# A change to a kernel

A Trainium2 kernel in raw Bass. Each change is traced through the code before it is run; then its result is given, and at the end why.

## The inputs

From the reference program:

~~~python
D_MODEL = 1024
BATCH = 1
SEQ = 512
DEPTH = 1
N_MIXERS = 2
D_RNN = 1280
LRU_BLOCKS = 16
LRU_BLOCK_W = D_RNN // LRU_BLOCKS
CONV_W = 4
LRU_C = 8.0
N_HEADS = 16
N_KV_HEADS = 4
HEAD_DIM = 64
GROUP = N_HEADS // N_KV_HEADS
WINDOW = 128
ATT_BLOCK = WINDOW
Q_DIM = N_HEADS * HEAD_DIM
KV_DIM = N_KV_HEADS * HEAD_DIM
QKV_DIM = Q_DIM + 2 * KV_DIM
N_GROUPS = 4
EXPERTS_PER_GROUP = 8
N_EXPERTS = N_GROUPS * EXPERTS_PER_GROUP
TOP_K = 2
D_EXPERT = 512
MOE_BLOCK = 128
ALPHA = (2 * DEPTH) ** 0.25
BETA = (8 * DEPTH) ** -0.25
LN_EPS = 1e-5
N_REC_LAYERS = (DEPTH + N_MIXERS - 1) // N_MIXERS
N_ATT_LAYERS = DEPTH // N_MIXERS
DEPTH_2 = 2
FOURIER_WIDTH = 512
FOURIER_GROUP = FOURIER_WIDTH // N_GROUPS
CONV_WIDTH = 512
CONV_K = 3
POOL_WIDTH = 512
POOL_GROUP = POOL_WIDTH // N_GROUPS
POOL_WINDOWS = (2, 4, 8, 16)
OUT_GROUP = D_MODEL // N_GROUPS
N_BRANCHES = 3
D_FF = 2816
EPS = 1e-6
OFF_F = 0
OFF_B = OFF_F + FOURIER_WIDTH
OFF_C = OFF_B + CONV_WIDTH
def setup_inputs(seed=0):
    out = dict(first_inputs(seed))
    for name, value in second_inputs(seed + 1).items():
        if name != "x":
            out[name + "_2"] = value
    return out
def setup_inputs(seed=0):
    import zlib
    import numpy as np
    out = dict(_drawn_inputs(seed))
    spreads = {}
    factors = {'rec_b_r': 25.311,
     'rec_b_i': 22.874,
     'moe_b_group': 5.355,
     'moe_b_expert': 4.321,
     'g_ffn1_2': 4.136,
     'pool_scale_2': 22.042,
     'g_ffn2_2': 34.131,
     'g_final_2': 22.911,
     'g_mix_2': 3.591}
    for name, (base, spread) in spreads.items():
        noise = np.random.default_rng([zlib.crc32(name.encode()), seed]).standard_normal(out[name].shape)
        drawn = base * np.exp(spread * noise) if base else spread * noise
        out[name] = __import__('jax').numpy.asarray(drawn.astype(out[name].dtype))
    for name, factor in factors.items():
        out[name] = (out[name] * factor).astype(out[name].dtype)
    return out
~~~

## The kernel

This version passes the check below. Parts that the changes do not touch are left out, as marked.

~~~python
from contextlib import ExitStack
import concourse.bass as bass
from concourse import mybir
F32 = mybir.dt.float32
F32R = mybir.dt.float32r
BF16 = mybir.dt.bfloat16
U32 = mybir.dt.uint32
ALU = mybir.AluOpType
ACT = mybir.ActivationFunctionType
AX_X = mybir.AxisListType.X
P = 128
T = 512
D = 1024
# ... lines 14 to 22 left out
NE = NG * EPG
FE = 512
# ... lines 25 to 32 left out
FIRST = P // 2
NPAIR = NE // 2
EXTRA = 2 * T // (FIRST + 1)
FULL = -(-(T - FIRST) // P)
NBLK = NPAIR + EXTRA
# ... lines 38 to 146 left out
    owner, total, slot, landed, before = {}, [0] * NRAW + [16] * 4 + [0] * (NMORE + NLATE - 4), [], [], []
# ... lines 148 to 166 left out
def bank_table():
# ... lines 168 to 182 left out
        for half in range(2):
# ... lines 184 to 186 left out
        for half in range(2):
# ... lines 188 to 190 left out
    for half in range(2):
        use(("xt", 0, half), "xlo", half + 1)
    for n in range(NPAIR + 1):
        for h in range(2):
            if n < NPAIR:
                use(("up", n, h, 0), "sil", 2 * n + h + 1)
                use(("up", n, h, 1), "hd", 2 * n + h + 1)
                if h == 1 and n + 1 < NPAIR:
                    for half in range(2):
                        use(("xt", n + 1, half), "xlo", 2 * n + half + 3)
            if n >= 1:
                use(("dn", n - 1, h, 0), "yea", 2 * n - 1 + h)
                use(("dn", n - 1, h, 1), "yev", 2 * n - 1 + h)
        if n == 0:
            use("gates", "lgc", 5, (turn[0] + 2) % RING)
        if n < NPAIR:
# ... lines 207 to 209 left out
    for l in range(LAYERS):
        for i in (2 * l, 2 * l + 1):
            for j in range(UP):
# ... lines 213 to 217 left out
                if j == 0:
                    use(("stat", 3 * l + 2 * (i % 2)), "rs1", 3 * l + 2 * (i % 2) + 1, 7)
                for m in range(2):
                    use(("Z", n, m), "c12", 2 * n + 1 + m, 2 + m)
                if 2 <= j < 2 * CHUNKS:
                    for pos in range(4 * (j % 2), 4 * (j % 2) + 4):
                        use(("dn2", i, j // 2 - 1, pos), "res", res_count(i, 8 * (j // 2 - 1) + pos), (4, 5, 6, 7)[pos % 4])
            for pos in range(DT):
                use(("dn2", i, CHUNKS - 1, pos), "res", res_count(i, 8 * (CHUNKS - 1) + pos), (6, 7, 2, 3)[pos % 4])
            if i % 2 == 0:
                turn[0] = 5
                for c in range(4):
                    use(("F", l, c), "fu", 4 * l + c + 1)
                    if c == 1:
                        use(("stat", 3 * l + 1), "rs1", 3 * l + 2, 7)
                for what in ("c0", "dft_c", "c1", "p0", "c2", "dft_s", "p1", "c3", "p2", "p3"):
# ... lines 234 to 244 left out
                    else:
                        use(("Pp", l, int(what[1])), "pu", 4 * l + int(what[1]) + 1)
# ... lines 247 to 251 left out
                for pos in range(DT):
                    use(("wo", l, pos), "res", 88 * l + 40 + pos + 1)
    use(("stat", 6), "rs1", 7, 7)
    for g in range(2 * TT):
        use(("row", g), "fin_p" if g % 2 else "fin_a", g // 2 + 1, (0, 1, 4, 5, 6, 2, 3, 7)[g])
    place, last = {}, {}
    for key, b, name, count in uses:
        place[key] = (b, last.get(b))
        last[b] = (name, count)
# ... lines 261 to 267 stand in the diff
    with ExitStack() as ctx:
        def sb(name, shape, dt=F32, into=None):
            return (into or ctx).enter_context(nc.sbuf_tensor(name, shape, dt))
        s = {name: ctx.enter_context(nc.semaphore("s_" + name)) for name in SIGNALS}
        s_raw = [ctx.enter_context(nc.semaphore(f"s_raw{i}")) for i in range(NRAW + NMORE + NLATE)]
        s_xt = s_raw[NRAW:NRAW + 4]
        s_y = [ctx.enter_context(nc.semaphore(f"s_y{i}")) for i in range(4)]
        s_gather = [ctx.enter_context(nc.semaphore(f"s_gather{i}")) for i in range(3)]
        s_sum = [ctx.enter_context(nc.semaphore(f"s_sum{i}")) for i in range(4)]
        bank = [ctx.enter_context(nc.psum_tensor(f"bank{i}", [P, 512], F32)) for i in range(8)]
# ... lines 278 to 284 left out
        with ExitStack() as first:
            x_tok = sb("x_tok", [P, TT, D], into=first)
# ... lines 287 to 300 left out
            with ExitStack() as moe:
# ... lines 302 to 317 left out
                gidx = sb("gidx", [P, NBLK], U32, moe)
                gtab = sb("gtab", [P, NBLK], into=moe)
# ... lines 320 to 323 left out
                sil = sb("sil", [P, 2, FE], into=moe)
                hd = sb("hd", [P, 2, FE], into=moe)
                hT_hi = sb("hT_hi", [P, 2, FE], F32R, moe)
                hT_lo = sb("hT_lo", [P, 2, FE], F32R, moe)
                with ExitStack():
                    with ExitStack() as router:
                        x1T = sb("x1T", [P, DT, T], into=router)
                    with ExitStack() as branch_only:
                        o_raw = sb("o_raw", [P, W], into=branch_only)
# ... lines 333 to 339 stand in the diff
                        grest = sb("grest", [P, 2, 2 * TT], into=branch_only)
                        other = sb("other", [P, 2], into=branch_only)
                        hidx = sb("hidx", [P, 2, NPAIR], U32, branch_only)
                        numg = sb("numg", [P, 2 * TT, 3, NBLK], BF16, branch_only)
        sb("pad_g", [P, 16])
        g_hi = sb("g_hi", [P, 8, T], F32R)
        g_lo = sb("g_lo", [P, 8, T], F32R)
# ... lines 347 to 388 left out
        x1_dram = nc.dram_tensor("x1_rows", (T, D), F32, kind="Internal").ap()
        r_dram = nc.dram_tensor("r_rows", (T, D), F32, kind="Internal").ap()
# ... lines 391 to 393 left out
        def par(name, k=0):
# ... lines 395 to 397 left out
        slot, landed, before = slot_table(loads)
# ... lines 399 to 405 left out
        def bank_of(key):
            return bank[bank_place[key][0]]
# ... lines 408 to 443 left out
        ADDED = 2 * NPAIR
# ... lines 445 to 476 left out
        def sync_program(e):
            def load(k):
# ... lines 479 to 482 left out
                elif slot[k] == NRAW:
                    e.wait_ge(s["ri"], 2 * RT)
# ... lines 485 to 497 left out
        def tensor_program(e):
# ... lines 499 to 527 left out
            def recur(j):
# ... lines 529 to 531 left out
                for m, name in enumerate("ri"):
# ... lines 533 to 538 left out
                    f.then_inc(s["ri"], 1)
# ... lines 540 to 546 left out
            for k in range(RT):
# ... lines 548 to 550 left out
                for tt in range(TT):
                    for half in range(2):
                        f = mm3(outs[2 * tt + half][:, :], x_hi[:, y, tt * P:(tt + 1) * P], x_lo[:, y, tt * P:(tt + 1) * P],
                                hi[:, half * T:(half + 1) * T], lo[:, half * T:(half + 1) * T], k == 0, k == RT - 1)
                        if k == RT - 1 and (tt, half) != (TT - 1, 1):
                            f.then_inc(s["rout"], 1)
                f.then_inc(s["used"], 1)
            def logits(tt):
# ... lines 559 to 565 left out
                f.then_inc(s["lgm"], 1)
            e.wait_ge(s["par"], 32)
            e.wait_ge(s["router"], 32)
# ... lines 569 to 576 left out
            e.wait_ge(s["lgc"], 1)
# ... lines 578 to 581 left out
            f.then_inc(s["lgm"], 1)
# ... lines 583 to 593 left out
            f.then_inc(s["rkm"], 1)
# ... lines 595 to 625 left out
            def down(n, h):
                b0, b1 = free_bank(("dn", n, h, 0)), free_bank(("dn", n, h, 1))
                for q in range(FET):
# ... lines 629 to 631 left out
                    for half, b in enumerate((b0, b1)):
                        f = mm3(b[:, :], hT_hi[:, n % 2, q * P:(q + 1) * P], hT_lo[:, n % 2, q * P:(q + 1) * P],
                                hi[:, half * T:(half + 1) * T], lo[:, half * T:(half + 1) * T], q == 0, q == FET - 1)
                        if half == 0 and q == FET - 1:
                            f.then_inc(s["dnm"], 1)
# ... lines 637 to 658 left out
            with e.If(more != 0):
                e.wait_ge(s["yea"], 2 * NPAIR)
                e.wait_ge(s["yev"], 2 * NPAIR)
                for x in range(EXTRA):
                    e.wait_ge(s["b_rows"], 16 * (x + 1))
                    for half in range(2):
                        if x >= 1:
                            e.wait_ge(s["b_dve"], 18 * x - 16)
                        transpose4(lambda q: xe[:, 0, (4 * half + q) * P:(4 * half + q + 1) * P], bank[half]) \
                            .then_inc(s["b_pe"], 1)
                    e.wait_ge(s["b_dve"], 18 * x + 2)
                    for m in range(2):
                        if x >= 1:
                            e.wait_ge(s["b_dve"], 18 * x - 7)
                        for q in range(4):
                            e.wait_ge(s["b_dve"], b_low(12 * x + 4 * m + q))
# ... lines 675 to 679 left out
                    e.wait_ge(s["b_dve"], 18 * x + 11)
                    transpose4(lambda q: hd[:, 0, q * P:(q + 1) * P], bank[4]).then_inc(s["b_pe"], 1)
# ... lines 682 to 723 left out
            def up_pair(i, j):
# ... lines 725 to 757 left out
                else:
                    for m in range(2):
                        hi, lo = weights(("AB", i, j, m))
                        b = free_bank(("Y", n, m))
                        terms(b, hi[:, T:W], lo[:, T:W], 1, ks, True, True).then_inc(s["pr"], 1)
                for m in range(2):
                    hi, lo = weights(("S", i, j, m))
                    e.wait_ge(s["snap"], 6 * n + 1 + m)
                    terms(xs[m], hi[:, T:W], lo[:, T:W], 4, ks, False, True).then_inc(s["pr"], 1)
# ... lines 767 to 769 left out
                for m in range(2):
                    hi, lo = weights(("S", i, j, m))
                    b = free_bank(("Z", n, m))
                    terms(b, hi, lo, 3, ks, True, True).then_inc(s["pr"], 1)
                for m in range(2):
                    hi, lo = weights(("D", i, j, m))
                    e.wait_ge(s["snap"], 6 * n + 3 + m)
                    terms(xs[m], hi, lo, 5, ks, False, True).then_inc(s["pr"], 1)
                for m in range(2):
                    e.wait_ge(s["elo"], 2 * n + 1 + m)
                    e.wait_ge(s["snap"], 6 * n + 5 + m)
                    terms(bank_of(("Z", n, m)), e_hi[:, m, :], e_lo[:, m, :], 2, ks, False, True).then_inc(s["pr"], 1)
                for m in range(2):
                    hi, lo = weights(("D", i, j, m))
                    e.wait_ge(s["c22"], 2 * n + 1 + m)
                    terms(xs[m], hi[:, T:W], lo[:, T:W], 6, ks, False, True).then_inc(s["pr"], 1)
# ... lines 786 to 934 left out
            rows = {}
# ... lines 936 to 966 left out
        def scalar_program(e):
            made = [0]
            def high(c):
                while made[0] <= min(c, NCH - 1):
# ... lines 971 to 983 left out
                    e.activation(split_of(k)[0], source_of(k), ACT.Copy).then_inc(s["hi"], 1)
# ... lines 985 to 989 left out
            e.dma_start(params[:, :], io["params"]).then_inc(s["par"], 16)
            e.dma_start(consts[:, :], io["consts"]).then_inc(s["par"], 16)
            for k in range(DT):
                if k % 2 == 0:
                    e.wait_ge(s_xt[k // 2], 16)
                e.activation(x_hi[:, k, :], hs[:, k, :], ACT.Copy).then_inc(s["xhi"], 1)
            c8, minus_c8 = lamw[:, 7, :], lamw[:, 0, :]
            def recur(j):
                r = j % 2
                e.wait_ge(s["ri"], 2 * j + 1)
                if j >= 2:
                    e.wait_ge(s["av"], j - 1)
                e.activation(rg[:, r, :], bank_of(("r", j))[:, :], ACT.Sigmoid, bias=par("b_r", j)).then_inc(s["sg"], 1)
                e.wait_ge(s["ri"], 2 * j + 2)
                if j >= 2:
                    e.wait_ge(s["hh"], j - 1)
                e.activation(ig[:, r, :], bank_of(("i", j))[:, :], ACT.Sigmoid, bias=par("b_i", j)).then_inc(s["sg"], 1)
                e.wait_ge(s["sg"], 2 * j + 1)
                if j == 0:
                    e.wait_ge(s["spp"], SOFTPLUS_STEPS)
                if j >= 2:
                    e.wait_ge(s["mvp"], j - 1)
                e.activation(th[:, r, :], rg[:, r, :], ACT.Tanh, scale=c8[:, j:j + 1]).then_inc(s["th"], 1)
                e.activation(av[:, r, :], rg[:, r, :], ACT.Exp, scale=minus_c8[:, j:j + 1]).then_inc(s["av"], 1)
                e.wait_ge(s["mvp"], j + 1)
                e.activation(mv[:, r, :], mv[:, r, :], ACT.Sqrt).then_inc(s["rt1"], 1)
            def split_y(j):
# ... lines 1017 to 1019 left out
                e.activation(x_hi[:, (DT + j) % RT, :], hs[:, j, :], ACT.Copy).then_inc(s["yhi"], 1)
            for j in range(RT):
# ... lines 1022 to 1027 left out
                e.activation(xrp[:, j % 2, CONV_W - 1:], bank_of(("in", j))[:, :], ACT.Copy).then_inc(s["xr"], 1)
                if j == 0:
                    e.dma_start(bd[:, :, :], io["bd"]).then_inc(s["bd"], 16)
                    e.dma_start(x_tok[:, :, :], io["x"]).then_inc(s["xin"], 16)
                    e.wait_ge(s["par"], 32)
                    e.activation(lamw[:, 0, :], params[:, PCOL["lam"]:PCOL["lam"] + RT], ACT.Abs).then_inc(s["spa"], 1)
                    e.wait_ge(s["spa"], 1)
                    e.activation(lamw[:, 1, :], lamw[:, 0, :], ACT.Exp, scale=-1.0).then_inc(s["spa"], 1)
                if j >= BEHIND:
                    recur(j - BEHIND)
            for j in range(RT):
# ... lines 1039 to 1044 left out
                e.activation(gate[:, j % 2, :], bank_of(("in", RT + j))[:, :], ACT.Gelu_apprx_tanh).then_inc(s["gl"], 1)
# ... lines 1046 to 1052 left out
            e.dma_start(wr[:, :, :], io["wr"]).then_inc(s["router"], 16)
            e.dma_start(br[:, :], io["br"]).then_inc(s["router"], 16)
            for tt in range(TT + 1):
                if tt < TT:
                    e.wait_ge(s["stt"], 4 * tt + 4)
                    e.activation(st[:, tt, 15:16], st[:, tt, 14:15], ACT.Sqrt).then_inc(s["sd"], 1)
                if tt >= 1:
                    a = tt - 1
                    for half in range(2 if a < TT - 1 else 1):
                        e.wait_ge(s["turn"], 2 * a + half + 1)
                        b = bank_of(("turn", a, half))
                        for n in range(4):
                            k = 4 * half + n
                            e.activation(x1T[:, k, a * P:(a + 1) * P], b[:, n * P:(n + 1) * P], ACT.Identity,
                                         scale=par("ln_g", k), bias=par("ln_b", k)).then_inc(s["x1t"], 1)
            for tt in range(TT):
                for half in range(2):
                    e.wait_ge(s["turn"], 2 * TT + 2 * tt + half + 1)
                    e.activation(x_tok[:, tt, half * T:(half + 1) * T], bank_of(("back", tt, half))[:, :], ACT.Copy) \
# ... lines 1072 to 1078 left out
            def x_turn(n):
                for half in range(2):
# ... lines 1081 to 1083 left out
                    e.activation(xeT_hi[:, n % 2, half * T:(half + 1) * T], bank_of(("xt", n, half))[:, :], ACT.Copy) \
                        .then_inc(s["xhi2"], 1)
            def up(n, h):
                rows = slice(h * FIRST, (h + 1) * FIRST)
                for m, name in enumerate(("moe1", "moe3")):
                    for q in range(4):
                        weights(at[name, 2 * n + h, q])
                        if h == 1 and m == 1 and q == 1 and n + 1 < NPAIR:
                            x_turn(n + 1)
                    if m == 0:
                        e.wait_ge(s["used"], at[name, 2 * n + h, 3] + 1)
                        if n >= 2:
                            e.wait_ge(s["hd"], 2 * n - 3 + h)
                        e.activation(sil[rows, n % 2, :], bank_of(("up", n, h, 0))[rows, :], ACT.Silu).then_inc(s["sil"], 1)
            def h_turn(n):
                e.wait_ge(s["htn"], n + 1)
                if n >= 2:
# ... lines 1101 to 1108 stand in the diff
                    if n < NPAIR:
                        up(n, h)
                    if n >= 1:
                        down(n - 1, h)
                if n < NPAIR:
                    h_turn(n)
            e.wait_ge(s["cntok"], 1)
            more = e.value_load(cnt[0:1, 0:1], min_val=0, max_val=EXTRA)
            with e.If(more != 0):
                e.wait_ge(s["used"], C_DENSE)
                e.wait_ge(s["yev"], 2 * NPAIR)
                for x in range(EXTRA):
                    for half in range(2):
                        e.wait_ge(s["b_pe"], 15 * x + half + 1)
                        e.activation(xeT_hi[:, 0, half * T:(half + 1) * T], bank[half][:, :], ACT.Copy).then_inc(s["b_act"], 1)
                    def split(n):
# ... lines 1125 to 1127 left out
                        e.activation(o_hi[:, :], o_raw[:, :], ACT.Copy).then_inc(s["b_act"], 1)
                    for n in range(8):
                        split(12 * x + n)
                        if n == 3:
                            e.wait_ge(s["b_pe"], 15 * x + 6)
                            e.activation(sil[:, 0, :], bank[2][:, :], ACT.Silu).then_inc(s["b_act"], 1)
                    e.wait_ge(s["b_pe"], 15 * x + 11)
                    e.activation(hT_hi[:, 0, :], bank[4][:, :], ACT.Copy).then_inc(s["b_act"], 1)
                    for n in range(8, 12):
                        split(12 * x + n)
                e.wait_ge(s["b_store"], 16 * EXTRA)
            e.wait_ge(s["rsum"], 16 * ADDED)
            e.wait_ge(s["rst"], 16 * TT)
            e.wait_ge(s["x1d"], 16 * TT)
            for tt in range(TT):
                e.dma_start(x_tok[:, tt, :], r_dram[tt * P:(tt + 1) * P, :]).then_inc(s_y[tt], 16)
            for tt in range(TT + 1):
                if tt < TT:
                    e.wait_ge(s["stt"], 4 * TT + 4 * tt + 4)
                    e.activation(st[:, tt, 15:16], st[:, tt, 14:15], ACT.Sqrt).then_inc(s["sd"], 1)
                if 1 <= tt < TT:
# ... lines 1149 to 1151 left out
                    e.activation(x, x, ACT.Identity, scale=st[:, a, 16:17], bias=st[:, a, 17:18]).then_inc(s["xn2"], 1)
# ... lines 1153 to 1162 left out
            def finish(p, n, name, count):
# ... lines 1164 to 1168 left out
                if not FORMS[p]:
                    e.activation(xg_hi[:, j, :], xT[:, j, :], ACT.Copy, scale=par(*GAINS[p][j])).then_inc(s["xgh"], 1)
# ... lines 1171 to 1174 left out
                if n % 2 == 0:
                    e.wait_ge(s["xgf"], f + 1)
                    e.activation(xf_hi[:, k, 0:HALF], t[:, 0, 0:HALF], ACT.Copy, scale=-1.0).then_inc(s["xgh"], 1)
# ... lines 1178 to 1180 left out
                e.activation(xf_hi[:, k, HALF:3 * HALF], t[:, 1, :], ACT.Copy).then_inc(s["xgh"], 1)
                e.wait_ge(s["xgf"], f + 5)
                e.activation(xf_hi[:, k, 3 * HALF:5 * HALF], t[:, 2, :], ACT.Copy).then_inc(s["xgh"], 1)
                e.wait_ge(s["xgf"], f + 6)
                e.activation(xf_hi[:, k, 5 * HALF:7 * HALF], t[:, 3, :], ACT.Copy).then_inc(s["xgh"], 1)
                square(p, n)
            for n, j in enumerate(TILES):
                if n % 2 == 0:
                    e.wait_ge(s["fin"], n + 1)
                    e.activation(xT[:, j, :], bank_of(("fin", n))[:, :], ACT.Identity,
                                 scale=par("ln_g", DT + j), bias=par("ln_b", DT + j)).then_inc(s["fta"], 1)
# ... lines 1192 to 1194 left out
            def root(p):
                e.wait_ge(s["rs1"], p + 1)
                e.activation(rsq[:, :], rsq[:, :], ACT.Sqrt).then_inc(s["rs2"], 1)
            def split(g, src):
                e.activation(pair_of(g)[0], src, ACT.Copy).then_inc(s["ghi"], 1)
            def up_act(n):
                for h in range(2):
                    e.wait_ge(s["uu"], 2 * n + 1 + h)
                    e.activation(uu[:, n % UP % 2, h, :], uu[:, n % UP % 2, h, :], ACT.Silu).then_inc(s["sl"], 1)
            def up_split(n):
                j = n % UP
                for h in range(2):
                    e.wait_ge(s["mm"], 2 * n + 1 + h)
                    e.activation(g_hi[:, hidden(j) + 2 * h, :], vv[:, n % UP % 2, h, :], ACT.Copy).then_inc(s["ghi"], 1)
            def take(n, key, step, which):
                for m in range(2):
                    e.wait_ge(s["pr"], 14 * n + step + m)
                    if n >= 1:
                        e.wait_ge(s[("c11", "c12", "c22")[which]], 2 * n - 1 + m)
                    e.activation(snap[:, m, which, :], bank_of((key, n, m))[:, 0:HALF], ACT.Copy).then_inc(s["snap"], 1)
            def high_e(n):
                for m in range(2):
                    i, j = n // UP, n % UP
                    e.wait_ge(s["wsum"], 4 * n + 3 + m)
                    if n >= 1:
                        e.wait_ge(s["pr"], 14 * (n - 1) + 11 + m)
                    e.activation(e_hi[:, m, :], up_raw(i, j, m, 0)[:, T:W], ACT.Copy).then_inc(s["ehi"], 1)
# ... lines 1222 to 1256 left out
            def mixers(l):
# ... lines 1258 to 1267 left out
                def pool_branch(i):
# ... lines 1269 to 1271 left out
                    e.wait_ge(s["pu"], 4 * l + i + 1)
                    e.wait_ge(s["zf"], 8 * l + Z_FREE[f"p{i}"] + 1)
                    e.activation(z[:, half:half + T], tmp[:, i % 2, :], ACT.Copy).then_inc(s["pz"], 1)
                    e.wait_ge(s["pp"], 4 * l + i + 1)
# ... lines 1276 to 1284 left out
                for r in range(8):
                    e.wait_ge(*((s["tsm"], 7 * l + r + 1) if r < 7 else released(at["dft_c", l])))
                    e.activation(pair_of(PAIR_A + r)[0], bank_of(("ts", l, r))[:, :], ACT.Copy).then_inc(s["ahi"], 1)
# ... lines 1288 to 1295 left out
                for g in range(4):
# ... lines 1297 to 1302 left out
                    e.activation(tmp[:, q, :], bank_of(("tm", l, g))[:, :], ACT.Copy).then_inc(s["tmc"], 1)
# ... lines 1304 to 1327 left out
            e.wait_ge(s["rs1"], 7)
            e.activation(rcol[:, :], rcol[:, :], ACT.Sqrt).then_inc(s["rs2"], 1)
            e.wait_ge(s["rs3"], 7)
            for tt in range(TT):
                e.wait_ge(s["fin"], DT + 2 * tt + 1)
                e.activation(xT[:, 2 * tt, :], bank_of(("row", 2 * tt))[:, :], ACT.Copy, scale=rcol[:, tt:tt + 1]) \
                    .then_inc(s["fin_a"], 1)
        def pool_program(e):
            made = [0]
            def weights(c):
                while made[0] <= min(c + LOOK, NCH - 1):
                    k = made[0]
                    if on_pool(k):
                        hi, lo = split_of(k)
                        e.wait_ge(s["hi"], k + 1)
                        e.tensor_tensor(lo, raw_of(k), hi.bitcast(F32), ALU.subtract).then_inc(s["lo_pool"], 1)
# ... lines 1344 to 1367 left out
            def recur(j):
# ... lines 1369 to 1373 left out
                e.wait_ge(s["sg"], 2 * j + 2)
# ... lines 1375 to 1388 left out
            def gather(n):
                if n == 0:
                    e.wait_ge(s["idx"], 3)
                    e.wait_ge(s["rows"], 1)
                    e.wait_ge(s["x1d"], 16 * TT)
                if n >= 3:
                    e.wait_ge(s["xtn"], 2 * n - 4)
# ... lines 1396 to 1416 stand in the diff
                e.wait_ge(s["rows"], tt + 3)
                e.dma_start(r_dram[tt * P:(tt + 1) * P, :], x_tok[:, tt, :]).then_inc(s["rst"], 16)
# ... lines 1419 to 1434 stand in the diff
                e.wait_ge(s["b_clear"], 1)
# ... lines 1436 to 1445 stand in the diff
                    for n, (name, q) in enumerate([("moe1", q) for q in range(4)] + [("moe3", q) for q in range(4)]
                                                  + [("moe2", q) for q in range(FET)]):
                        if 12 * x + n >= 1:
                            e.wait_ge(s["b_dve"], b_low(12 * x + n - 1))
                        e.indirect_dma_start(
# ... lines 1451 to 1459 stand in the diff
                    e.wait_ge(s["sqr"], 8 * p + n + 1)
                    if n >= 2:
                        e.wait_ge(s["acc"], ACC0[p] + n - 1)
                    e.tensor_tensor(rsq[:, :], rsq[:, :], sq[:, n % 2, :], ALU.add).then_inc(s["acc"], 1)
            def weight_sums(i, j):
                n = UP * i + j
                high = [io[f"{w}_{'ab'[i % 2]}"][i // 2, j + UP] for w in ("w1", "w3")]
# ... lines 1467 to 1481 left out
            def mixers(l):
# ... lines 1483 to 1488 left out
                def conv_branch(i):
# ... lines 1490 to 1495 left out
                    e.wait_ge(s["rs3"], p + 1)
# ... lines 1497 to 1533 left out
        def vector_program(e):
# ... lines 1535 to 1541 left out
                        e.tensor_tensor(lo, source_of(k), hi.bitcast(F32), ALU.subtract).then_inc(s["lo"], 1)
# ... lines 1543 to 1565 left out
            def conv(j):
                e.wait_ge(s["xr"], j + 1)
                if j == 0:
                    e.wait_ge(s["par"], 32)
# ... lines 1570 to 1575 left out
            def recur(j):
# ... lines 1577 to 1579 left out
                e.scalar_tensor_tensor(mv[:, r, :], mv[:, r, :], 1.0, th[:, r, :], ALU.add, ALU.mult).then_inc(s["mvp"], 1)
            def scan(j):
                r = j % 2
                e.wait_ge(s["rt1"], j + 1)
# ... lines 1584 to 1624 left out
            for tt in range(TT + 1):
                if tt < TT:
                    for half in range(2):
                        o = 2 * tt + half
                        e.wait_ge(*((s["rout"], o + 1) if o < 7 else (s["used"], 3 * RT)))
# ... lines 1630 to 1636 left out
                if tt >= 1:
                    a = tt - 1
                    e.wait_ge(s["sd"], a + 1)
# ... lines 1640 to 1650 left out
            e.wait_ge(s["lgm"], TT)
            e.wait_ge(s["router"], 32)
            e.tensor_scalar(lgT[:, :], bank[7][0:NG + NE, :], br[:, :], None, ALU.add).then_inc(s["lgc"], 1)
            e.wait_ge(s["lgm"], TT + 1)
            e.tensor_copy(lg[:, :, :], bank_of("lgt")[:, 0:TT * (NG + NE)].rearrange("p (a n) -> p a n", a=TT)) \
                .then_inc(s["lgc"], 1)
            e.wait_ge(s["lgc"], 2)
# ... lines 1658 to 1669 left out
            def step(op):
                steps[0] += 1
                op.then_inc(s["rtc"], 1)
                e.wait_ge(s["rtc"], steps[0])
# ... lines 1674 to 1695 left out
            e.wait_ge(s["rkm"], 1)
            e.tensor_copy(rt[:, 11:13, :, :].rearrange("p k a n -> p (k a n)")[:, 0:(TT + 1) * NE],
                          bank_of("rank")[:, 0:(TT + 1) * NE]).then_inc(s["lgc"], 1)
            e.wait_ge(s["lgc"], 3)
# ... lines 1700 to 1748 left out
            e.tensor_scalar(Tb(0), bank_of("table")[:, 0:NBLK], 1.0, None, ALU.subtract).then_inc(s["lgc"], 1)
            e.wait_ge(s["lgc"], 4)
            step(e.tensor_scalar(Tb(1), Tb(0), 0.0, float(8 * T), ALU.is_lt, ALU.mult))
            step(e.tensor_tensor(Tb(2), Tb(0), Tb(1), ALU.add))
            e.tensor_copy(gidx[:, :], Tb(2)).then_inc(s["idx"], 1)
# ... lines 1754 to 1768 left out
            def x_turn(n):
                for half in range(2):
                    o = slice(half * T, (half + 1) * T)
                    e.wait_ge(s["xhi2"], 2 * n + half + 1)
                    e.tensor_tensor(xeT_lo[:, n % 2, o], bank_of(("xt", n, half))[:, :], xeT_hi[:, n % 2, o].bitcast(F32),
                                    ALU.subtract).then_inc(s["xlo"], 1)
            def up(n, h):
                rows = slice(h * FIRST, (h + 1) * FIRST)
                for m, name in enumerate(("moe1", "moe3")):
                    for q in range(4):
                        weights(at[name, 2 * n + h, q])
                        if h == 1 and m == 1 and q == 1 and n + 1 < NPAIR:
                            x_turn(n + 1)
                e.wait_ge(s["used"], at["moe3", 2 * n + h, 3] + 1)
                e.wait_ge(s["sil"], 2 * n + h + 1)
                if n >= 2:
                    e.wait_ge(s["htn"], n - 1)
                e.tensor_tensor(hd[rows, n % 2, :], sil[rows, n % 2, :], bank_of(("up", n, h, 1))[rows, :], ALU.mult) \
                    .then_inc(s["hd"], 1)
            def gate_parts():
# ... lines 1789 to 1795 left out
                step(e.tensor_scalar(other[:, 0:1], consts[:, C_ROW4:C_ROW4 + 1], 4.0 * FIRST - 2.0, float(8 * T),
                                     ALU.is_gt, ALU.mult))
                step(e.tensor_scalar(other[:, 1:2], other[:, 0:1], -1.0, float(8 * T), ALU.mult, ALU.add))
                for h in range(2):
                    step(e.tensor_scalar(Tb(1), Tb(2), other[:, h:h + 1], None, ALU.add))
                    step(e.tensor_copy(hidx[:, h, :], Tb(1)[:, 0:NPAIR]))
# ... lines 1802 to 1805 left out
            def gate_table():
                b = bank_of("gates")
                e.wait_ge(s["tbm"], 2)
                step(e.tensor_copy(gtab[:, :], b[:, 2 * NBLK:3 * NBLK]))
                step(e.tensor_tensor(gtab[:, :], gtab[:, :], b[:, NBLK:2 * NBLK], ALU.add))
                e.tensor_tensor(gtab[:, :], gtab[:, :], b[:, 0:NBLK], ALU.add).then_inc(s["lgc"], 1)
                e.wait_ge(s["lgc"], 5)
            def h_turn(n):
                e.wait_ge(s["hhi"], n + 1)
                e.tensor_tensor(hT_lo[:, n % 2, :], bank_of(("ht", n))[:, :], hT_hi[:, n % 2, :].bitcast(F32),
                                ALU.subtract).then_inc(s["hlo"], 1)
            def down(n, h):
# ... lines 1818 to 1830 stand in the diff
                    if n < NPAIR:
                        up(n, h)
                    if n == 0 and h == 0:
                        gate_parts()
                    if n >= 1:
                        down(n - 1, h)
                if n == 0:
                    gate_table()
                if n < NPAIR:
# ... lines 1840 to 1842 left out
            with e.If(more != 0):
                e.wait_ge(s["used"], C_DENSE)
                e.wait_ge(s["yea"], 2 * NPAIR)
                for x in range(EXTRA):
                    for half in range(2):
                        o = slice(half * T, (half + 1) * T)
                        e.wait_ge(s["b_act"], 16 * x + half + 1)
                        e.tensor_tensor(xeT_lo[:, 0, o], bank[half][:, :], xeT_hi[:, 0, o].bitcast(F32),
                                        ALU.subtract).then_inc(s["b_dve"], 1)
                    def split(n):
                        e.wait_ge(s["b_act"], b_high(n))
                        e.tensor_tensor(o_lo[:, :], o_raw[:, :], o_hi[:, :].bitcast(F32), ALU.subtract).then_inc(s["b_dve"], 1)
                    for n in range(8):
                        split(12 * x + n)
                    e.wait_ge(s["b_pe"], 15 * x + 10)
                    e.wait_ge(s["b_act"], 16 * x + 7)
                    e.tensor_tensor(hd[:, 0, :], sil[:, 0, :], bank[3][:, :], ALU.mult).then_inc(s["b_dve"], 1)
                    e.wait_ge(s["b_act"], 16 * x + 12)
                    e.tensor_tensor(hT_lo[:, 0, :], bank[4][:, :], hT_hi[:, 0, :].bitcast(F32),
                                    ALU.subtract).then_inc(s["b_dve"], 1)
# ... lines 1863 to 1873 stand in the diff
                    e.wait_ge(s_y[tt], 16)
                    statistics(tt, 4 * TT)
                if tt >= 1:
                    a = tt - 1
                    e.wait_ge(s["sd"], TT + a + 1)
                    e.reciprocal(st[:, a, 16:17], st[:, a, 15:16]).then_inc(s["srec"], 1)
                    e.wait_ge(s["srec"], TT + 2 * a + 1)
# ... lines 1881 to 1886 left out
            def finish(p, n, name, count):
                j = TILES[n]
                e.wait_ge(s[name], count)
                if GAINS[p] is None:
                    e.tensor_scalar(ft[:, n // 4, n % 4, :], xT[:, j, :], par("g_final", j), None, ALU.mult) \
                        .then_inc(s["fin_g"], 1)
                    return
                if not FORMS[p]:
# ... lines 1895 to 1897 left out
                    e.tensor_scalar(t, xT[:, j, :], par(*GAINS[p][j]), None, ALU.mult).then_inc(s["xgf"], 1)
# ... lines 1899 to 1906 left out
                e.tensor_scalar(t[:, n % 2, :], xT[:, j, :], par(*GAINS[p][j]), None, ALU.mult).then_inc(s["xgf"], 1)
# ... lines 1908 to 1926 left out
            for n, j in enumerate(TILES):
                if n % 2:
                    e.wait_ge(s["fin"], n + 1)
                    e.tensor_scalar(xT[:, j, :], bank_of(("fin", n))[:, :], par("ln_g", DT + j), par("ln_b", DT + j),
# ... lines 1931 to 1935 left out
            def root(p):
                e.wait_ge(s["stm"], p + 1)
                e.tensor_scalar(rsq[:, :], bank[7][:, :], 1.0 / D, RMS_EPS, ALU.mult, ALU.add).then_inc(s["rs1"], 1)
                e.wait_ge(s["rs2"], p + 1)
                e.reciprocal(rsq[:, :], rsq[:, :]).then_inc(s["rs3"], 1)
                e.wait_ge(s["rs3"], p + 1)
# ... lines 1942 to 1947 left out
            def residual(n, b, done, coef):
                j = TILES[n]
                e.wait_ge(*done)
                e.scalar_tensor_tensor(xT[:, j, :], b[:, :], coef, xT[:, j, :], ALU.mult, ALU.add).then_inc(s["res"], 1)
            def scaled(dst, c, use, sem):
                e.wait_ge(*released(c))
                e.tensor_tensor(dst, bank_of(use)[:, :], rsq[:, :], ALU.mult).then_inc(s[sem], 1)
            def first_corner(n):
                for m in range(2):
                    e.wait_ge(s["pr"], 14 * n + 3 + m)
# ... lines 1958 to 1962 left out
            def last_corner(n):
                for m in range(2):
                    e.wait_ge(s["pr"], 14 * n + 9 + m)
# ... lines 1966 to 1970 left out
            def upper_corner(n):
                for m in range(2):
                    e.wait_ge(s["pr"], 14 * n + 11 + m)
                    e.wait_ge(s["snap"], 6 * n + 3 + m)
                    e.tensor_tensor((vv[:, n % UP % 2, 0, HALF:T] if m else uu[:, n % UP % 2, 0, HALF:T]),
                                    bank_of(("Z", n, m))[:, 0:HALF], snap[:, m, 1, :], ALU.subtract).then_inc(s["c12"], 1)
            def lower_corner(n):
                for m in range(2):
                    e.wait_ge(s["pr"], 14 * n + 13 + m)
                    e.tensor_tensor((vv[:, n % UP % 2, 1, 0:HALF] if m else uu[:, n % UP % 2, 1, 0:HALF]),
                                    bank_of(("X", n, m))[:, 0:HALF], rsq[:, 0:HALF], ALU.mult).then_inc(s["c21"], 1)
# ... lines 1982 to 1987 left out
            def up_second(n):
# ... lines 1989 to 1993 left out
                for h in range(2):
                    e.wait_ge(s["vv"], 2 * n + 1 + h)
                    e.wait_ge(s["sl"], 2 * n + 1 + h)
                    if h == 1:
                        e.wait_ge(s["c21"], 2 * n + 2)
                    e.tensor_tensor(v[:, h, :], v[:, h, :], uu[:, n % UP % 2, h, :], ALU.mult).then_inc(s["mm"], 1)
# ... lines 2000 to 2078 left out
            def mixers(l):
                p = 3 * l + 1
                H = T // 2
                def chained(op):
                    steps[0] += 1
                    op.then_inc(s["rtc"], 1)
                    e.wait_ge(s["rtc"], steps[0])
# ... lines 2086 to 2098 left out
                def conv_branch(i):
# ... lines 2100 to 2115 left out
                    e.tensor_tensor(u, u, bank_of(("B", l, i))[:, :], ALU.mult).then_inc(s["cm"], 1)
                def conv_end(i):
                    split(PAIR_C + i, tmp[:, i % 2, :])
                def pool_branch(i):
# ... lines 2120 to 2126 left out
                    e.wait_ge(s["pz"], 4 * l + i + 1)
# ... lines 2128 to 2140 left out
                    e.tensor_tensor(m, m, tmp[:, r, :], ALU.subtract).then_inc(s["pp"], 1)
# ... lines 2142 to 2146 left out
                for r in range(8):
                    e.wait_ge(s["ahi"], 8 * l + r + 1)
                    hi, lo = pair_of(PAIR_A + r)
                    e.tensor_tensor(lo, bank_of(("ts", l, r))[:, :], hi.bitcast(F32), ALU.subtract).then_inc(s["alo"], 1)
# ... lines 2151 to 2207 left out
            e.tensor_scalar(rcol[:, :], bank[7][:, 0:TT], 1.0 / D, RMS_EPS, ALU.mult, ALU.add).then_inc(s["rs1"], 1)
            e.wait_ge(s["rs2"], 7)
            e.reciprocal(rcol[:, :], rcol[:, :]).then_inc(s["rs3"], 1)
            e.wait_ge(s["rs3"], 7)
# ... lines 2212 to 2305 left out
    for half in (1, 2, 4, 8):
# ... lines 2307 to 2312 left out
    half = T // 2
# ... lines 2314 to 2341 left out
~~~

## The check

Each version is built for the chip and then run in the instruction-level simulator with its race detector on. The run must end, and the outputs must be finite and agree with the reference within bounds. A version can fail by a data race, a semaphore race, a deadlock, NaN or inf, wrong values, a read of memory that it has not written, or a refusal by the build. The simulator fills memory that was never written with NaN and refuses most reads of bytes that still belong to an earlier tile. The race detector takes semaphore waits and drains, with what follows from them, as order. Queue order serves between TensorE's matmuls and transposes, except in the row-tile case below; on another engine it does not order a compute instruction's write after an earlier compute instruction's read, whatever the distance. It also counts as data races, when nothing orders them, two engines on one PSUM bank and 32-partition quadrant, reads included; two matmuls from different row tiles of one tiling mode into one bank and quadrant; and two Pool instructions in which different Q7 cores both read or both write the same 16 partitions, the cores being counted from each operand's start partition. A wait on an engine's compute instruction covers its earlier compute instructions. Most reads of SBUF or PSUM bytes last written under another tensor's name are refused, padding included.

## Change 1, to the kernel above

~~~diff
--- before.py
+++ after.py
@@ -261,7 +261,7 @@
     return place
 SIGNALS = """acc ahi alo av b_act b_clear b_dve b_pe b_rows b_store b_weight bd c11 c12 c21 c22 cg cleared cm cntok cv cvr
 cvv dnm ehi elo fin fin_a fin_g fin_p fo fta ftd fu ga gat gex ghi gl glo gm gr gs hd hh hhi hi hlo htn idx ix
-lgc lgm lo lo_pool mm mvp out par pp pr pu pz res ri rkm rin rout rst rsum router rows rs1 rs2 rs3 rt1 rtc sd sg sil sl
+lgc lgm lo lo_pool mm mvp out par pp pr pu pz res ri rkm rout rst rsum router rows rs1 rs2 rs3 rt1 rtc sd sg sil sl
 smm snap spa spp spr sq sqr srec stm stt sum tbm th tmc tmf tmm tsm turn un used uu vv wsum wt x1d x1g x1t xgf
 x1v xgh xgl xhi xhi2 xin xlo xlo0 xn xn2 xnv xr xtn yea yev yhi ylo yy zf zp zz""".split()
 def build(nc, io):
@@ -333,7 +333,7 @@
                         o_hi = sb("o_hi", [P, W], F32R, branch_only)
                         o_lo = sb("o_lo", [P, W], F32R, branch_only)
                         xe = sb("xe", [P, 3, D], into=branch_only)
-                        rows_r = sb("rows_r", [P, D], into=branch_only)
+                        ye = sb("ye", [P, 2, D], into=branch_only)
                         xeT_hi = sb("xeT_hi", [P, 2, D], F32R, branch_only)
                         xeT_lo = sb("xeT_lo", [P, 2, D], F32R, branch_only)
                         gpart = sb("gpart", [P, 3, 2 * TT], BF16, branch_only)
@@ -1101,8 +1101,17 @@
                     e.wait_ge(s["used"], at["moe2", 2 * n - 3, 3] + 1)
                 e.activation(hT_hi[:, n % 2, :], bank_of(("ht", n))[:, :], ACT.Copy).then_inc(s["hhi"], 1)
             def down(n, h):
+                rows = slice(h * FIRST, (h + 1) * FIRST)
                 for q in range(FET):
                     weights(at["moe2", 2 * n + h, q])
+                e.wait_ge(s["dnm"], 2 * n + h + 1)
+                e.wait_ge(s["lgc"], 5)
+                if n >= 1:
+                    e.wait_ge(s["rsum"], 16 * (2 * n + h - 1))
+                else:
+                    e.wait_ge(s["rows"], 2)
+                e.activation(ye[rows, h, 0:T], bank_of(("dn", n, h, 0))[rows, :], ACT.Copy, scale=gtab[rows, n:n + 1]) \
+                    .then_inc(s["yea"], 1)
             x_turn(0)
             for n in range(NPAIR + 1):
                 for h in range(2):
@@ -1396,21 +1405,19 @@
                 e.indirect_dma_start(
                     xe[:, n % 3, :], None, x1_dram, bass.IndirectOffsetOnAxis(ap=gidx[:, n:n + 1], axis=0),
                     bounds_check=T - 1, oob_is_err=False).then_inc(s_gather[n % 3], 16)
-            def rows_in(i):
-                e.indirect_dma_start(
-                    rows_r[:, :], None, r_dram, bass.IndirectOffsetOnAxis(ap=hidx[:, i % 2, i // 2:i // 2 + 1], axis=0),
-                    bounds_check=T - 1, oob_is_err=False).then_inc(s["rin"], 16)
             def rows_out(i):
                 e.wait_ge(s["yea"], i + 1)
                 e.wait_ge(s["yev"], i + 1)
+                if i >= 1:
+                    e.wait_ge(s["rsum"], 16 * i)
                 e.indirect_dma_start(
-                    r_dram, bass.IndirectOffsetOnAxis(ap=hidx[:, i % 2, i // 2:i // 2 + 1], axis=0), rows_r[:, :], None,
-                    bounds_check=T - 1, oob_is_err=False).then_inc(s["rsum"], 16)
+                    r_dram, bass.IndirectOffsetOnAxis(ap=hidx[:, i % 2, i // 2:i // 2 + 1], axis=0), ye[:, i % 2, :], None,
+                    bounds_check=T - 1, oob_is_err=False, compute_op=ALU.add).then_inc(s["rsum"], 16)
             e.wait_ge(s["turn"], 4 * TT)
             e.memset(xe[:, :, :], 0.0).then_inc(s["rows"], 1)
             gather(0)
             gather(1)
-            e.memset(rows_r[:, :], 0.0).then_inc(s["rows"], 1)
+            e.memset(ye[:, :, :], 0.0).then_inc(s["rows"], 1)
             for tt in range(TT):
                 e.tensor_scalar(x_tok[:, tt, :], x_tok[:, tt, :], ALPHA, 1.0, ALU.mult, ALU.mult).then_inc(s["rows"], 1)
             for tt in range(TT):
@@ -1419,16 +1426,12 @@
             gather(2)
             e.wait_ge(s["rst"], 16 * TT)
             e.wait_ge(s["idx"], 4)
-            rows_in(0)
             e.wait_ge(s["cntok"], 1)
             more = e.value_load(cnt[0:1, 0:1], min_val=0, max_val=EXTRA)
             for i in range(ADDED):
                 if i % 2 == 0 and i // 2 + 3 < NPAIR:
                     gather(i // 2 + 3)
                 rows_out(i)
-                e.wait_ge(s["rsum"], 16 * (i + 1))
-                if i + 1 < ADDED:
-                    rows_in(i + 1)
             with e.If(more != 0):
                 e.wait_ge(s["used"], C_DENSE)
                 e.memset(o_raw[:, :], 0.0).then_inc(s["b_clear"], 1)
@@ -1436,10 +1439,6 @@
                 for x in range(EXTRA):
                     if x >= 1:
                         e.wait_ge(s["b_pe"], 15 * x - 13)
-                        e.wait_ge(s["b_store"], 16 * x)
-                    e.indirect_dma_start(
-                        rows_r[:, :], None, r_dram, bass.IndirectOffsetOnAxis(ap=gidx[:, NPAIR + x:NPAIR + x + 1], axis=0),
-                        bounds_check=T - 1, oob_is_err=False).then_inc(s["rin"], 16)
                     e.indirect_dma_start(
                         xe[:, 0, :], None, x1_dram, bass.IndirectOffsetOnAxis(ap=gidx[:, NPAIR + x:NPAIR + x + 1], axis=0),
                         bounds_check=T - 1, oob_is_err=False).then_inc(s["b_rows"], 16)
@@ -1451,9 +1450,10 @@
                             o_raw[:, :], None, io[name + "_rows"], bass.IndirectOffsetOnAxis(ap=widx[:, x, q:q + 1], axis=0),
                             bounds_check=NE * P * 4 - 1, oob_is_err=False).then_inc(s["b_weight"], 16)
                     e.wait_ge(s["b_dve"], 18 * x + 18)
+                    e.wait_ge(*((s["b_store"], 16 * x) if x >= 1 else (s["rsum"], 16 * ADDED)))
                     e.indirect_dma_start(
-                        r_dram, bass.IndirectOffsetOnAxis(ap=gidx[:, NPAIR + x:NPAIR + x + 1], axis=0), rows_r[:, :], None,
-                        bounds_check=T - 1, oob_is_err=False).then_inc(s["b_store"], 16)
+                        r_dram, bass.IndirectOffsetOnAxis(ap=gidx[:, NPAIR + x:NPAIR + x + 1], axis=0), ye[:, 0, :], None,
+                        bounds_check=T - 1, oob_is_err=False, compute_op=ALU.add).then_inc(s["b_store"], 16)
                 e.wait_ge(s["b_store"], 16 * EXTRA)
             def squares(p, first, last):
                 for n in range(first, last):
@@ -1818,13 +1818,13 @@
                 rows = slice(h * FIRST, (h + 1) * FIRST)
                 for q in range(FET):
                     weights(at["moe2", 2 * n + h, q])
-                e.wait_ge(s["dnm"], 2 * n + h + 1)
-                e.wait_ge(s["rin"], 16 * (2 * n + h + 1))
-                e.scalar_tensor_tensor(rows_r[rows, 0:T], bank_of(("dn", n, h, 0))[rows, :], gtab[rows, n:n + 1],
-                                       rows_r[rows, 0:T], ALU.mult, ALU.add).then_inc(s["yea"], 1)
                 e.wait_ge(s["used"], at["moe2", 2 * n + h, FET - 1] + 1)
-                e.scalar_tensor_tensor(rows_r[rows, T:D], bank_of(("dn", n, h, 1))[rows, :], gtab[rows, n:n + 1],
-                                       rows_r[rows, T:D], ALU.mult, ALU.add).then_inc(s["yev"], 1)
+                if n >= 1:
+                    e.wait_ge(s["rsum"], 16 * (2 * n + h - 1))
+                else:
+                    e.wait_ge(s["rows"], 2)
+                e.tensor_scalar(ye[rows, h, T:D], bank_of(("dn", n, h, 1))[rows, :], gtab[rows, n:n + 1], None,
+                                ALU.mult).then_inc(s["yev"], 1)
             x_turn(0)
             for n in range(NPAIR + 1):
                 for h in range(2):
@@ -1863,11 +1863,11 @@
                     for n in range(8, 12):
                         split(12 * x + n)
                     e.wait_ge(s["b_pe"], 15 * x + 15)
-                    e.wait_ge(s["rin"], 16 * (ADDED + x + 1))
+                    e.wait_ge(*((s["b_store"], 16 * x) if x >= 1 else (s["rsum"], 16 * ADDED)))
                     for half in range(2):
                         o = slice(half * T, (half + 1) * T)
-                        e.scalar_tensor_tensor(rows_r[:, o], bank[5 + half][:, :], gtab[:, NPAIR + x:NPAIR + x + 1],
-                                               rows_r[:, o], ALU.mult, ALU.add).then_inc(s["b_dve"], 1)
+                        e.tensor_scalar(ye[:, 0, o], bank[5 + half][:, :], gtab[:, NPAIR + x:NPAIR + x + 1], None,
+                                        ALU.mult).then_inc(s["b_dve"], 1)
                 e.wait_ge(s["b_store"], 16 * EXTRA)
             for tt in range(TT + 1):
                 if tt < TT:
~~~

### Trace

1. The hunks, in order.
 - SIGNALS drops `rin`.
 - `rows_r [P, D]` (4 KiB per partition) becomes `ye [P, 2, D]` (8 KiB) in `branch_only`.
 - Scalar `down` gains waits on `dnm`, `lgc`, `rsum` or `rows`, and an ACTIVATE from bank ("dn", n, h, 0) to `ye[rows, h, 0:T]` that increments `yea`.
 - Pool loses `rows_in`; `rows_out` gains a wait on `rsum` and scatters `ye[:, i % 2, :]` with `compute_op=ALU.add`. The memset moves to `ye`.
 - The Pool loop loses its wait after each scatter and the read-back.
 - The extra blocks lose the `rows_r` gather and a `b_store` wait; their scatter accumulates from `ye[:, 0, :]` behind a new wait.
 - Vector `down` keeps only the upper half, as a `tensor_scalar` to `ye[rows, h, T:D]`.
 - Vector's extra-block tail writes `ye[:, 0, o]`.

2. Name removal. The shown uses of `s["rin"]` were two gathers on Pool, one wait in Vector's `down` and one in the extra tail. All four go. Other uses in left-out lines cannot be seen.

3. Space and overlay. Growth is 4 KiB per partition. The total cannot be formed, because most allocations are left out. The only tensor in the earlier `router` scope is `x1T [P, DT, T]`, 8 × 512 × 4 = 16 KiB. With W = 1024, implied by the slices `hi[:, half * T:(half + 1) * T]`, `o_raw`, `o_hi` and `o_lo` take 12 KiB and `xe` runs from 12 to 24 KiB. So `ye` starts past `x1T` and takes no bytes from it. The tensors after it shift by 4 KiB, still past `x1T`.

4. First write of `ye`. Does any read precede a write under that name? `e.memset(ye[:, :, :], 0.0).then_inc(s["rows"], 1)` is the second `rows` increment, after the `xe` memset. Both halves and all 128 partitions are written, so a scatter of `ye[:, 0, :]` that reads partitions 64 to 127 finds zeros. Both writers wait `rows` >= 2 at n = 0, which orders memset before write on each engine.

5. Reuse of a `ye` slot, first trips. Item i = 2n + h uses slot h.
 - i = 0 and i = 1 wait for `rows` 2.
 - i = 2 (n = 1, h = 0) waits `rsum` >= 16 × 1, the completion of scatter 0, the last reader of slot 0.
 - i = 3 waits 32, scatter 1.
 - In general the wait is 16(i − 1), and scatter i − 2 brings `rsum` to 16(i − 1). It matches in the middle (i = 10: 144, scatter 8) and on the last trip (i = 31, taking NPAIR = 16: 480, scatter 29).

 Can a partial count from a later DMA fill in? Scatter i is issued only behind `rsum` >= 16i, so one is in flight at a time and each multiple of 16 is a full completion.

6. Data for the scatter. `rows_out(i)` waits `yea` >= i + 1 and `yev` >= i + 1. `yea` is incremented once per (n, h) by Scalar alone, `yev` once by Vector alone. Count i + 1 covers item i. The two engines write disjoint columns 0:T and T:D.

7. Accumulation in DRAM. Could two read-modify-writes of `r_dram` overlap? The Trainium skill's DMA page says another accumulate or write landing between an accumulate's read and write is lost, so the earlier semaphore must be awaited. For i >= 1, `e.wait_ge(s["rsum"], 16 * i)` does it; i = 0 is behind `e.wait_ge(s["rst"], 16 * TT)`. The same page forbids repeated indices within one accumulating DMA. A pair block holds two experts, 64 rows each, and `hidx` for each half adds 8T to the other half's indices, which exceed `bounds_check=T - 1` and are skipped. The rows left belong to one expert, whose tokens are distinct; the index construction itself is partly left out. Accumulation from Pool is the legal route.

8. PSUM. Tensor puts `dnm` on the last matmul of half 0, count 2n + h + 1, which is Scalar's wait. Vector's `used` wait on the last `moe2` chunk covers half 1. Bank reuse follows `use(("dn", n - 1, h, 0), "yea", 2 * n - 1 + h)`: for item (n − 1, h) the increment is number 2(n − 1) + h + 1 = 2n − 1 + h. The moved increment keeps its numbering and now marks Scalar's read; half 1 stays with `yev`.

9. `gtab` for Scalar. The new `lgc` >= 5 wait meets the last increment in `gate_table`. All shown `lgc` increments are on Vector.

10. Does Scalar's new blocking close a cycle? At n = 1, h = 0 Scalar has issued `up(1, 0)` and all four high parts of `moe2`, then waits `dnm` >= 1. That needs `hT_hi` (Scalar's earlier `h_turn(0)`), `hT_lo` and the low parts (Vector), and banks whose earlier uses precede it in the `use` list. Vector before its `down(0, 0)` needs `sil` 3, already issued. `gate_table` precedes Vector's n = 1 trip, so `lgc` 5 comes.
 At n = 2, Scalar's `down(1, 0)` needs `rsum` 16, from items already written. Pool at i = 2k first runs `gather(k + 3)`, waiting `xtn` >= 2k + 2, the transposes of pair k, which precede its `down`. No cycle appears; Tensor's own loop is left out.

11. The extra blocks. Vector's write to `ye[:, 0, o]` at x = 0 waits `rsum` 16 × ADDED, all dense scatters; it has also waited `yea` 2 × NPAIR. At x >= 1 it waits `b_store` 16x. Pool's scatter waits `b_dve` 18x + 18: 2 + 8 + 1 + 1 + 4 + 2 = 18, unchanged, and then the prior accumulate. The removed early `b_store` wait guarded `rows_r`; `xe[:, 0, :]` stays guarded by `b_pe` 15x − 13, and `o_raw` by `b_low`.

12. Waits lost on Pool after the loop. With `more == 0` the final scatter may be in flight when Pool moves on. The read-back of `r_dram` by Scalar waits `rsum` 16 × ADDED, and `squares` waits `sqr` from later work. Late loads over this region lie in left-out lines.

13. Operand legality. ACTIVATE Copy with a `[64, 1]` scale, PSUM to SBUF, and `tensor_scalar` with a pointer scalar are ordinary forms; partition starts are 0 and 64. Values are r + g·y in fp32 as before.

14. Forecast. No shown line fails. The riskiest access is the accumulating scatter into `r_dram`, closed by `e.wait_ge(s["rsum"], 16 * i)`. What remains is 4 KiB of unseen space and overlay, so a pass is expected.

Verdict before the run: it passes the check (chance of passing: 84 in 100).

### Result

The version passed the check. It also gave the right result on a Trainium2 chip.

## Why change 1 passed

A near version failed with a data race:

~~~text
RaceCondition: Single-core race (core 0)
WRITE(ye) without proper synchronization with prior op WRITE(ye) which is Pool instruction #63, but this WRITE is only synchronized with Pool instructions through #60.
Prior Instruction I-15130 :  PL Memset out=[dt.float32@ye_set:[[2048, 128], [1, 2048]]] mode=Const constant=0  update:S[s_rows]++1
Current Instruction I-2246 : ACT Activation wait:S[s_lgc]>=5 out=[dt.float32@ye_set:[[2048, 64], [1, 512]]] in=[dt.float32@bank0_set:[[512, 64], [1, 512]], 0, dt.float32@gtab_set:[[31, 64], [1, 1]], 0] func=ActivationFunctionType.Copy  update:S[s_yea]++1
~~~

From that version to this one:

~~~diff
--- before.py
+++ after.py
@@ -1109,4 +1109,6 @@
                 if n >= 1:
                     e.wait_ge(s["rsum"], 16 * (2 * n + h - 1))
+                else:
+                    e.wait_ge(s["rows"], 2)
                 e.activation(ye[rows, h, 0:T], bank_of(("dn", n, h, 0))[rows, :], ACT.Copy, scale=gtab[rows, n:n + 1]) \
                     .then_inc(s["yea"], 1)
@@ -1820,4 +1822,6 @@
                 if n >= 1:
                     e.wait_ge(s["rsum"], 16 * (2 * n + h - 1))
+                else:
+                    e.wait_ge(s["rows"], 2)
                 e.tensor_scalar(ye[rows, h, T:D], bank_of(("dn", n, h, 1))[rows, :], gtab[rows, n:n + 1], None,
                                 ALU.mult).then_inc(s["yev"], 1)
~~~

The easiest place to break is the first write into `ye`. Pool clears the whole tensor with `e.memset(ye[:, :, :], 0.0).then_inc(s["rows"], 1)`, the second `rows` increment. Scalar and Vector then write their column halves of the same bytes. At n = 0 there is no earlier scatter to wait for, so `e.wait_ge(s["rows"], 2)` orders the clear before the write on each engine.

The near version lacked that branch on both engines. Its message pairs Pool's Memset of `ye` (#63) with the ACT Activation whose printed wait is `S[s_lgc]>=5`; ordering reached Pool only through #60. `lgc` counts Vector's gate work, which does not imply that the memset has ended. The missing Vector wait is likely the same fault; the message names only Scalar. The rule is the check's: between two engines, semaphore waits and drains, with what follows from them, must reach the earlier write. In the kernel before the change, Vector's `rin` wait stood ahead of its writes to `rows_r`, behind a gather that Pool issued after the memset. The change removed that wait.

From i = 2 the slot is guarded by `rsum` >= 16(i − 1), the completion of scatter i − 2. The accumulates into `r_dram` are serialized by `e.wait_ge(s["rsum"], 16 * i)`, as the Trainium skill's DMA page requires.

The trace in hindsight. Step 4 decided it: it found the second `rows` increment and the wait for 2 on both writers; that wait is exactly what the near version lacked. Step 14 ranked the accumulating scatter as riskiest instead; that access is closed by the `rsum` chain too. Recounted: 16(i − 1) gives 144 at i = 10 and 480 at i = 31; `b_dve` totals 18 per extra block. Steps 2, 3, 7, 10 and 12 rested partly on left-out lines: other `rin` uses, total space, index construction, Tensor's loop and late loads over the region. The pass settles the build and the checker for these, and the correct chip run supports the accumulating scatter there.

To carry over. When a gather into a staging buffer is replaced by direct compute writes, check that the first write on every writing engine still waits for the buffer's initial memset, since the removed gather's semaphore may have been what ordered it.
